# A change to a kernel

A Trainium2 kernel in raw Bass. Each change is traced through the code before it is run; then its result is given, and at the end why.

## The inputs

From the reference program:

~~~python
D_MODEL = 1024
BATCH = 1
SEQ = 256
DEPTH = 1
HEAD_DIM = 64
ROPE_THETA = 500000.0
LN_EPS = 1e-5
NSA_HEADS = 8
NSA_KV_HEADS = 2
CMP_LEN = 32
CMP_STRIDE = 16
CMP_HIDDEN = 128
SEL_BLOCK = 64
SEL_COUNT = 16
WINDOW = 512
NSA_Q_CHUNK = 64
FORCE_BONUS = 1e4
DSA_HEADS = 4
IDX_HEADS = 8
IDX_DIM = 32
DSA_TOPK_MAX = 256
DSA_Q_CHUNK = 128
MEM_HEADS = 4
MEM_LEN = 256
PEER_HEADS = 8
PEER_N_KEYS = 128
PEER_KEY_DIM = 256
PEER_TOPK = 16
PEER_CHUNK = 128
PEER_N_EXPERTS = PEER_N_KEYS * PEER_N_KEYS
DEEPNORM_ALPHA = (2.0 * DEPTH) ** 0.25
DEEPNORM_BETA = (8.0 * DEPTH) ** -0.25
IN_SPLITS = (
    NSA_HEADS * HEAD_DIM,
    6 * NSA_KV_HEADS * HEAD_DIM,
    3 * NSA_HEADS,
    DSA_HEADS * HEAD_DIM,
    2 * HEAD_DIM,
    IDX_HEADS * IDX_DIM,
    IDX_DIM,
    IDX_HEADS,
    MEM_HEADS * HEAD_DIM,
)
IN_WIDTH = sum(IN_SPLITS)
kernel_name = 'hybrid_nsa_dsa_mem_peer_deepnorm'
_drawn_inputs = setup_inputs
def setup_inputs(seed: int = 0) -> dict:
    key = jax.random.key(seed)
    ks = jax.random.split(key, 24)
    f32 = jnp.float32
    d = HEAD_DIM
    nrm = lambda k, shape, s: jax.random.normal(k, shape, f32) * s
    x = nrm(ks[0], (BATCH, SEQ, D_MODEL), 1.0)
    mem = nrm(ks[1], (BATCH, MEM_LEN, D_MODEL), 1.0)
    start = jax.random.randint(ks[2], (BATCH, 1), 0, 2048)
    positions = (start + jnp.arange(SEQ)[None, :]).astype(jnp.int32)
    half = PEER_KEY_DIM // 2
    return {
        'x': x,
        'mem': mem,
        'positions': positions,
        'w_in': nrm(ks[3], (DEPTH, D_MODEL, IN_WIDTH), D_MODEL ** -0.5),
        'nsa_pe_k': nrm(ks[4], (DEPTH, CMP_LEN, d), 0.1),
        'nsa_pe_v': nrm(ks[5], (DEPTH, CMP_LEN, d), 0.1),
        'nsa_cmp_w1_k': nrm(ks[6], (DEPTH, CMP_LEN * d, CMP_HIDDEN), (CMP_LEN * d) ** -0.5),
        'nsa_cmp_w2_k': nrm(ks[7], (DEPTH, CMP_HIDDEN, d), CMP_HIDDEN ** -0.5),
        'nsa_cmp_w1_v': nrm(ks[8], (DEPTH, CMP_LEN * d, CMP_HIDDEN), (CMP_LEN * d) ** -0.5),
        'nsa_cmp_w2_v': nrm(ks[9], (DEPTH, CMP_HIDDEN, d), CMP_HIDDEN ** -0.5),
        'w_mem_kv': nrm(ks[10], (DEPTH, D_MODEL, 2 * MEM_HEADS * d), D_MODEL ** -0.5),
        'w_out': nrm(ks[11], (DEPTH, D_MODEL, D_MODEL), D_MODEL ** -0.5 * DEEPNORM_BETA),
        'ln1_g': 1.0 + nrm(ks[12], (DEPTH, D_MODEL), 0.02),
        'ln1_b': nrm(ks[13], (DEPTH, D_MODEL), 0.02),
        'peer_w_query': nrm(ks[14], (DEPTH, D_MODEL, PEER_HEADS * PEER_KEY_DIM), D_MODEL ** -0.5),
        'peer_sub_keys_1': nrm(ks[15], (DEPTH, PEER_N_KEYS, half), half ** -0.5),
        'peer_sub_keys_2': nrm(ks[16], (DEPTH, PEER_N_KEYS, half), half ** -0.5),
        'peer_u': nrm(ks[17], (DEPTH, PEER_N_EXPERTS, D_MODEL), D_MODEL ** -0.5),
        'peer_v': nrm(ks[18], (DEPTH, PEER_N_EXPERTS, D_MODEL), DEEPNORM_BETA),
        'ln2_g': 1.0 + nrm(ks[19], (DEPTH, D_MODEL), 0.02),
        'ln2_b': nrm(ks[20], (DEPTH, D_MODEL), 0.02),
    }
def setup_inputs(seed=0):
    import zlib
    import numpy as np
    out = dict(_drawn_inputs(seed))
    spreads = {}
    factors = {'nsa_pe_k': 6.483, 'ln2_g': 2.842, 'ln2_b': 2.949}
    for name, (base, spread) in spreads.items():
        noise = np.random.default_rng([zlib.crc32(name.encode()), seed]).standard_normal(out[name].shape)
        drawn = base * np.exp(spread * noise) if base else spread * noise
        out[name] = jnp.asarray(drawn.astype(out[name].dtype))
    for name, factor in factors.items():
        out[name] = (out[name] * factor).astype(out[name].dtype)
    return out
~~~

## The kernel

This version passes the check below. Parts that the changes do not touch are left out, as marked.

~~~python
from contextlib import ExitStack
import numpy as np
import concourse.bass as bass
import concourse.mybir as mybir
F32 = mybir.dt.float32
F32R = mybir.dt.float32r
I32 = mybir.dt.int32
U32 = mybir.dt.uint32
ALU = mybir.AluOpType
ACT = mybir.ActivationFunctionType
AX_X = mybir.AxisListType.X
P = 128
D = 1024
S = 256
T = S // P
KD = D // P
HD = 64
SCALE = HD ** -0.5
CMP_LEN, CMP_STRIDE = 32, 16
NC = (S - CMP_LEN) // CMP_STRIDE + 1
LP = CMP_LEN * HD // P
MEM = 256
TOPK_DSA = min(256, S // 4)
IDX_H, IDX_D = 8, 32
PH = 8
NK = 128
TK = 16
ALPHA = 2.0 ** 0.25
EPS = 1e-5
NEG = -1e38
# ... lines 31 to 38 stand in the diff
C_VC, C_VS, C_VW, C_VD, C_GATE, C_IW = 1504, 1632, 1760, 1888, 1952, 1976
C_ALL = 1984
N64 = 19
N32 = 9
CHUNKS = [(0, 512), (512, 512), (1024, 512), (1536, C_ALL - 1536)]
NQ, KS, KW, DQ, KDD, IQ, IK, KC, VC = 0, 4, 5, 6, 8, 9, 11, 12, 14
SLOTS = 16
COUNT = [TK // (i + 1) for i in range(TK)]
OFF = [sum(COUNT[:i]) for i in range(TK)]
NCAND = sum(COUNT)
RUNS = []
for _i in range(TK):
# ... lines 51 to 54 left out
K_ID, K_IOTA, K_TRI, K_CB, K_FREQ = 0, 128, 256, 512, 512 + T * NC
# ... lines 56 to 76 left out
A_XT = 16384
A_S = A_XT + 2048
# ... lines 79 to 84 left out
A_I = A_V + 512
A_R = A_I + 512
A_ALL = 32768
def peer_layer_kernel(nc, x, xT, memT, positions, w_tok, w_memq, w_memk, w_memv, w1k, w1v, w2k, w2v, peT,
                      w_out, ln1, wqa, wqb, subk, uT, pv, ln2, consts, out):
    with ExitStack() as ctx:
        def sb(name, shape, dt=F32):
            return ctx.enter_context(nc.sbuf_tensor(name, shape, dt))
        def sem(name):
            return ctx.enter_context(nc.semaphore(name))
        arena = sb("arena", [P, A_ALL])
        slab_at = nc.sbuf_base
        slab = sb("slab", [P, 4 * 4096 + 128])
        raw = slab[:, 0:8192].rearrange("p (b a n) -> p b a n", b=RB, a=2)
        lo = nc.alloc_sbuf_tensor_at("lo", [P, RB, 2, 1024], F32R, offset=slab_at)
        hi = nc.alloc_sbuf_tensor_at("hi", [P, 2, 2, 1024], F32R, offset=slab_at + 4 * 8320)
        x1hl = nc.alloc_sbuf_tensor_at("x1hl", [P, KD, 2, S], F32R, offset=slab_at + 4 * 12416)
        xs = sb("xs", [P, T, D])
        ahl = sb("ahl", [P, 2, 2, S], F32R)
        gel = sb("gel", [P, 2, S])
        oh = slab[:, 4096:6144].rearrange("p (b a q n) -> p b a q n", b=2, a=2, q=4)
        kc = slab[:, 6144:6144 + K_ALL]
        sm = slab[:, 6144 + K_ALL:8320]
        n2 = sb("n2", [P, 2, 4])
        lnst = sb("lnst", [P, T, 8])
        pos_i = sb("pos_i", [P, T], I32)
        ps = ctx.enter_context(nc.psum_tensor("ps", [P, 8, 512], F32))
        def ar(at, n):
            return arena[:, at:at + n]
        ident = kc[:, K_ID:K_ID + P]
        iota = kc[:, K_IOTA:K_IOTA + P]
        at = [0]
        def small(n):
# ... lines 118 to 134 left out
        slotT = small(3 * S).rearrange("p (a t) -> p a t", a=3)
# ... lines 136 to 156 left out
        TT = ar(A_TT, SLOTS * S).rearrange("p (s t) -> p s t", s=SLOTS)
        xb = ar(A_X, 2048).rearrange("p (b j n) -> p b j n", b=2, j=4)
        PT = ar(A_PT, 2048).rearrange("p (b j n) -> p b j n", b=2, j=4)
# ... lines 160 to 168 left out
        pcp = ar(CX + 920, 256).rearrange("p (h b) -> p h b", h=8)
        score = oh[:, 0, 0, :, :].rearrange("p a b -> p (a b)").rearrange("p (t s) -> p t s", t=T)
        dbias = oh[:, 0, 1, :, :].rearrange("p a b -> p (a b)").rearrange("p (t s) -> p t s", t=T)
        rl = PT
        pcT = ar(CX + 1176, 256).rearrange("p (g t) -> p g t", g=2)
        top8 = gcoef[:, 0:8]
        x1T = ar(A_XT, 2048).rearrange("p (k t) -> p k t", k=KD)
        wq_sb = [ar(A_WQA, 8192).rearrange("p (k n) -> p k n", k=KD),
                 ar(A_WQB, 8192).rearrange("p (k n) -> p k n", k=KD)]
        sc = ar(A_S, 4096).rearrange("p (t b n) -> p t b n", t=T, b=2 * PH)
        qT = ar(A_QT, 512).rearrange("p (b t) -> p b t", b=2)
        V = ar(A_V, 512).rearrange("p (t b k) -> p t b k", t=T, b=2 * PH)
        IX = ar(A_I, 512).bitcast(U32).rearrange("p (t b k) -> p t b k", t=T, b=2 * PH)
        IF = ar(A_R, 256).rearrange("p (b k) -> p b k", b=2 * PH)
        cand = ar(A_R + 256, PH * NCAND).rearrange("p (h c) -> p h c", h=PH)
        cande = ar(A_R + 656, PH * NCAND).rearrange("p (h c) -> p h c", h=PH)
        tv = ar(A_R + 1056, 128).rearrange("p (h k) -> p h k", h=PH)
# ... lines 186 to 193 stand in the diff
        G = arena[:, :].rearrange("p (c t) -> p c t", c=NK)
        ln2_sb = ar(0, 2048).rearrange("p (a n) -> p a n", a=2)
        l_const, l_pos, l_pe, l_x = sem("l_const"), sem("l_pos"), sem("l_pe"), sem("l_x")
        l_xT, l_mT, l_wmk, l_wmv, l_wmq = (sem(n) for n in ("l_xT", "l_mT", "l_wmk", "l_wmv", "l_wmq"))
        l_w = [sem(f"l_wtok{n}") for n in range(len(CHUNKS))]
        l_w1, l_w2, l_wo, l_ln1 = sem("l_w1"), sem("l_w2"), sem("l_wo"), sem("l_ln1")
        l_wqa, l_wqb, l_sk, l_ln2 = sem("l_wqa"), sem("l_wqb"), sem("l_sk"), sem("l_ln2")
        pe_proj, h_saved = sem("pe_proj"), sem("h_saved")
        pe_memp, mem_saved = sem("pe_memp"), sem("mem_saved")
        dve_chain = sem("dve_chain")
        ang_ready, trig = sem("ang_ready"), sem("trig")
        roped = sem("roped")
        gate_exp = sem("gate_exp")
        pe_tr, tr_saved = sem("pe_tr"), sem("tr_saved")
        flat_ready, pe_hid, hid_act = sem("flat_ready"), sem("pe_hid"), sem("hid_act")
        pad_zero, pe_kv, kv_saved = sem("pad_zero"), sem("pe_kv"), sem("kv_saved")
        pe_idx, relu_done, idx_read = sem("pe_idx"), sem("relu_done"), sem("idx_read")
        pe_cs, cx_ready, cx_exp, cp_ready = sem("pe_cs"), sem("cx_ready"), sem("cx_exp"), sem("cp_ready")
        pe_cT, cT_saved = sem("pe_cT"), sem("cT_saved")
        pe_s, neg_ready, exp_done, prob_ready = sem("pe_s"), sem("neg_ready"), sem("exp_done"), sem("prob_ready")
        pe_pT, pT_saved, pe_pv = sem("pe_pT"), sem("pT_saved"), sem("pe_pv")
        o_saved, pe_oT, oT_saved, pe_mix = sem("o_saved"), sem("pe_oT"), sem("oT_saved"), sem("pe_mix")
        centred, squared, var_ready, rooted = sem("centred"), sem("squared"), sem("var_ready"), sem("rooted")
        x1_ready, pe_xT, xT_saved, x1_split = sem("x1_ready"), sem("pe_xT"), sem("xT_saved"), sem("x1_split")
        pe_q, q_saved, pe_sk, sk_saved = sem("pe_q"), sem("q_saved"), sem("pe_sk"), sem("sk_saved")
        g_shift, g_exp, route_ready = sem("g_shift"), sem("g_exp"), sem("route_ready")
# ... lines 220 to 225 stand in the diff
        pe_h, gelu_done, gated, a_hi, a_lo, pe_y = (sem(n) for n in ("pe_h", "gelu_done", "gated", "a_hi", "a_lo", "pe_y"))
        y_ready, stored = sem("y_ready"), sem("stored")
        KINDS = [("sel", 0), ("sel", 1), ("win", 0), ("win", 1), ("mem", 0), ("dsa", 0)]
        GROUPS = [(t, k, g) for t in range(T) for k, g in KINDS]
        def width(t, k):
            return MEM if k == "mem" else P * (t + 1)
        def place(j):
# ... lines 233 to 238 stand in the diff
            sp.dma_start(xT_sb, xT).then_inc(l_xT, 16)
            for n, (c0, w) in enumerate(CHUNKS):
                sp.dma_start(w_t[:, :, c0:c0 + w], w_tok[:, :, c0:c0 + w]).then_inc(l_w[n], 16)
            sp.dma_start(w_mq, w_memq).then_inc(l_wmq, 16)
            sp.dma_start(memT_sb, memT).then_inc(l_mT, 16)
            sp.dma_start(w_mk, w_memk).then_inc(l_wmk, 16)
            sp.dma_start(w_mv, w_memv).then_inc(l_wmv, 16)
            sp.dma_start(w1[:, 0], w1k).then_inc(l_w1, 16)
            sp.dma_start(w1[:, 1], w1v).then_inc(l_w1, 16)
            sp.dma_start(w_o, w_out).then_inc(l_wo, 16)
            sp.wait_ge(pe_proj, T * len(CHUNKS))
            sp.dma_start(wq_sb[0], wqa).then_inc(l_wqa, 16)
            sp.wait_ge(pe_hid, 2)
            sp.dma_start(ln_sb, ln1.partition_broadcast(P)).then_inc(l_ln1, 16)
# ... lines 253 to 273 stand in the diff
            sp.wait_ge(stored, 16 * T)
        @block.gpsimd
        def _(pool):
            pool.dma_start(kc[:, :], consts).then_inc(l_const, 16)
            pool.dma_start(pos_i[:, :], positions).then_inc(l_pos, 16)
            pool.dma_start(pe_sb, peT).then_inc(l_pe, 16)
            pool.dma_start(w2k_sb, w2k).then_inc(l_w2, 16)
            pool.dma_start(w2v_sb, w2v).then_inc(l_w2, 16)
            pool.dma_start(subk_sb, subk).then_inc(l_sk, 16)
# ... lines 283 to 293 stand in the diff
                    if not first:
                        pool.wait_ge(pe_g, i * 2 + (b - 1))
                    pool.wait_ge(n2_ready, i * 2 + (b + 1))
                    pool.sem_inc(n2_seen, 1)
                    for q in range(POOL_HOT):
                        ins = nc.gpsimd.tensor_scalar(oh[:, b, 0, q, :], iota, n2[:, b, q:q + 1], None, ALU.is_equal)
                    ins.then_inc(oh2_ready, 1)
            pool.wait_ge(rT_saved, T)
            onehots(0, True)
# ... lines 303 to 311 stand in the diff
            def mm(o, lhsT, rhs, start, stop):
                return nc.tensor.matmul(o, lhsT, rhs, start=start, stop=stop, skip_group_check=True)
            pe.wait_ge(l_xT, 16)
            for t in range(T):
                for n, (c0, w) in enumerate(CHUNKS):
                    pe.wait_ge(l_w[n], 16)
                    for k in range(KD):
                        last = mm(ps[:, t * 4 + n, 0:w], xT_sb[:, k, t * P:(t + 1) * P], w_t[:, k, c0:c0 + w],
                                  k == 0, k == KD - 1)
                    last.then_inc(pe_proj, 1)
# ... lines 322 to 326 left out
            for m in range(6):
                a, b = m // 2, m % 2
                for k in range(KD):
# ... lines 330 to 335 left out
                    last = mm(ps[:, m, 0:S], *ops, k == 0, k == KD - 1)
                last.then_inc(pe_memp, 1)
# ... lines 338 to 342 left out
            for t in range(T):
                pe.wait_ge(roped, t + 1)
                for s, (kind, c0) in enumerate(src):
                    a = h[:, t, c0:c0 + P] if kind == "h" else dup[:, t, c0:c0 + P]
                    last = nc.tensor.transpose(ps[:, t * 4 + s // 4, (s % 4) * P:(s % 4 + 1) * P], a, ident)
                    if s % 4 == 3:
                        last.then_inc(pe_tr, 1)
            pe.wait_ge(l_w1, 32)
            pe.wait_ge(tr_saved, 8)
            for a in range(2):
                pe.wait_ge(flat_ready, a + 1)
                for l in range(LP):
                    last = mm(ps[:, a, 0:2 * NC], w1[:, a, l, :],
                              flat[:, a, l, :, :].rearrange("p g b -> p (g b)"), l == 0, l == LP - 1)
                last.then_inc(pe_hid, 1)
            pe.wait_ge(l_w2, 32)
            pe.wait_ge(hid_act, 3)
            mm(ps[:, 2, 0:2 * NC], w2k_sb, ghk[:, 0:2 * NC], True, True).then_inc(pe_kv, 1)
# ... lines 361 to 364 left out
            for t in range(T):
# ... lines 366 to 368 left out
                for i in range(IDX_H):
                    r = slice(32 * (i % 4), 32 * (i % 4) + 32)
                    last = mm(ps[:, i % 4, (i // 4) * S:(i // 4) * S + w],
                              TT[r, IQ + i // 4, t * P:(t + 1) * P], TT[r, IK, 0:w], i < 4, True)
                last.then_inc(pe_idx, 1)
            def cmp_scores(t):
                for hh in range(8):
                    g, j = hh // 4, hh % 4
                    last = mm(ps[:, 4 + g, j * 16:j * 16 + NC], TT[64 * g:64 * g + 64, NQ + j, t * P:(t + 1) * P],
                              kcT[64 * g:64 * g + 64, 0:NC], j == 0, True)
                last.then_inc(pe_cs, 1)
            def cmp_out(t):
                pe.wait_ge(cp_ready, t + 1)
                for g in range(2):
                    last = nc.tensor.transpose(ps[:, 4 + g, 0:P],
# ... lines 384 to 389 left out
            def scores(n):
# ... lines 391 to 397 left out
                for j in range(4):
# ... lines 399 to 409 left out
                    last = mm(ps[:, 2 * (n % 2) + pl // 2, (pl % 2) * S:(pl % 2) * S + w], *ops, pl % 2 == 0, True)
                last.then_inc(pe_s, 1)
            def turn(n):
# ... lines 413 to 417 left out
                for j in range(4):
                    for b in range(nb):
                        q = j * nb + b
                        last = nc.tensor.transpose(ps[:, 4 + q // 4, (q % 4) * P:(q % 4 + 1) * P],
                                                   xb[:, n % 2, j, b * P:(b + 1) * P], ident)
                last.then_inc(pe_pT, 1)
            def outputs(n):
# ... lines 425 to 427 left out
                for j in range(4):
                    for b in range(nb):
# ... lines 430 to 442 left out
                        last = mm(o, PT[:, n % 2, j, b * P:(b + 1) * P], v,
# ... lines 444 to 463 left out
            for t in range(T):
# ... lines 465 to 467 left out
                for k in range(KD):
                    last = nc.tensor.transpose(ps[:, 2 * t + k // 4, (k % 4) * P:(k % 4 + 1) * P],
                                               ocs[t][:, k * P:(k + 1) * P], ident)
                last.then_inc(pe_oT, 1)
            pe.wait_ge(l_wo, 16)
            for t in range(T):
                pe.wait_ge(oT_saved, t + 1)
                for half in range(2):
                    for k in range(KD):
                        last = mm(ps[:, 4 + 2 * t + half, :], oT[:, k, t * P:(t + 1) * P],
                                  w_o[:, k, half * 512:(half + 1) * 512], k == 0, k == KD - 1)
                last.then_inc(pe_mix, 1)
            for t in range(T):
                pe.wait_ge(x1_ready, t + 1)
                for k in range(KD):
                    last = nc.tensor.transpose(ps[:, 2 * t + k // 4, (k % 4) * P:(k % 4 + 1) * P],
                                               xs[:, t, k * P:(k + 1) * P], ident)
                last.then_inc(pe_xT, 1)
# ... lines 486 to 488 left out
            def subkey_scores(b):
# ... lines 490 to 492 left out
                for t in range(T):
                    last = mm(ps[:, 6 + b % 2, t * P:(t + 1) * P], qT[:, b % 2, t * P:(t + 1) * P],
                              subk_sb[:, b % 2, :], t == 0, True)
                last.then_inc(pe_sk, 1)
            for b in range(2 * PH):
                if b == PH:
                    pe.wait_ge(l_wqb, 16)
                if b >= 2:
                    pe.wait_ge(q_saved, b - 1)
                for k in range(KD):
                    last = mm(ps[:, 4 + b % 2, 0:S], wq_sb[b // PH][:, k, (b % PH) * P:(b % PH + 1) * P],
                              x1T[:, k, :], k == 0, k == KD - 1)
                last.then_inc(pe_q, 1)
# ... lines 506 to 515 stand in the diff
                    pe.wait_ge(oh_ready, i * 2 + (b + 1))
# ... lines 517 to 522 stand in the diff
                    last.then_inc(pe_g, 1)
# ... lines 524 to 540 stand in the diff
                for t in range(T):
                    vs = ((0, hi[:, b % 2, 1, :]), (0, lo[:, b % RB, 1, :]), (1, hi[:, b % 2, 1, :]))
                    for m, (part, v) in enumerate(vs):
                        for half in range(2):
# ... lines 545 to 560 stand in the diff
            act.wait_ge(ang_ready, 1)
            nc.scalar.activation(sinv, turns, ACT.Sin).then_inc(trig, 1)
            nc.scalar.activation(cosv, ang, ACT.Sin).then_inc(trig, 1)
            for t in range(T):
                for n, (c0, w) in enumerate(CHUNKS):
                    act.wait_ge(pe_proj, t * 4 + n + 1)
                    nc.scalar.copy(h[:, t, c0:c0 + w], ps[:, t * 4 + n, 0:w]).then_inc(h_saved, 1)
                nc.scalar.activation(gate[:, t, :, :].rearrange("p h b -> p (h b)"),
                                     ps[:, t * 4 + 3, C_GATE - 1536:C_GATE - 1536 + 24], ACT.Exp, scale=-1.0
                                     ).then_inc(gate_exp, 1)
            for m in range(6):
                act.wait_ge(pe_memp, m + 1)
                nc.scalar.copy(mq[:, m // 2, m % 2, :], ps[:, m, 0:S]).then_inc(mem_saved, 1)
            for t in range(T):
                for q in range(4):
                    act.wait_ge(pe_tr, t * 4 + q + 1)
                    v = ps[:, t * 4 + q, :].rearrange("p (s n) -> p s n", s=4)
                    if q < 3:
                        nc.scalar.copy(TT[:, 4 * q:4 * q + 4, t * P:(t + 1) * P], v).then_inc(tr_saved, 1)
                    else:
                        nc.scalar.copy(TT[0:64, 12:16, t * P:(t + 1) * P], v[0:64])
                        if t == 0:
                            nc.scalar.copy(TT[64:128, 12:16, 0:P - 1], v[64:128, :, 1:P]).then_inc(tr_saved, 1)
                        else:
                            nc.scalar.copy(TT[64:128, 12:16, P - 1:2 * P - 1], v[64:128]).then_inc(tr_saved, 1)
            act.wait_ge(pad_zero, 1)
            act.wait_ge(pe_hid, 1)
            nc.scalar.activation(ghk[:, 0:2 * NC], ps[:, 0, 0:2 * NC], ACT.Gelu).then_inc(hid_act, 1)
            act.wait_ge(pe_hid, 2)
            for g in range(2):
                nc.scalar.activation(ghv[:, g, :, 0:NC],
                                     ps[:, 1, g * NC:(g + 1) * NC].unsqueeze(1).to_broadcast([P, 4, NC]),
                                     ACT.Gelu).then_inc(hid_act, 1)
            for t in range(T):
# ... lines 595 to 598 left out
                for i in range(IDX_H):
                    nc.scalar.activation(rl[:, i // 4, i % 4, 0:w],
                                         ps[:, i % 4, (i // 4) * S:(i // 4) * S + w], ACT.Relu).then_inc(relu_done, 1)
            def cmp_exp(t):
                act.wait_ge(cx_ready, t + 1)
                nc.scalar.activation(pc, pc, ACT.Exp, scale=SCALE).then_inc(cx_exp, 1)
            def save_o(t):
                act.wait_ge(pe_pv, (t + 1) * len(KINDS))
                for half in range(2):
                    nc.scalar.copy(ocs[t][:, half * 512:(half + 1) * 512], ps[:, 6 + half, :]).then_inc(o_saved, 1)
            act.wait_ge(idx_read, 16)
            for n, (t, k, g) in enumerate(GROUPS):
# ... lines 611 to 621 left out
                if n % len(KINDS) == 0:
                    act.wait_ge(pe_cT, t + 1)
                    nc.scalar.copy(pcT, ps[:, 4:6, 0:P]).then_inc(cT_saved, 1)
# ... lines 625 to 631 left out
            for t in range(T):
                act.wait_ge(pe_oT, t + 1)
                nc.scalar.copy(oT[:, :, t * P:(t + 1) * P],
                               bank2(t).rearrange("p (k n) -> p k n", k=KD)).then_inc(oT_saved, 1)
# ... lines 636 to 643 left out
            for t in range(T):
                act.wait_ge(pe_xT, t + 1)
                nc.scalar.copy(x1T[:, :, t * P:(t + 1) * P],
                               bank2(t).rearrange("p (k n) -> p k n", k=KD)).then_inc(xT_saved, 1)
            def save_scores(b):
                act.wait_ge(pe_sk, b + 1)
                nc.scalar.copy(sc[:, :, b, :], ps[:, 6 + b % 2, 0:S].rearrange("p (t n) -> p t n", t=T)
                               ).then_inc(sk_saved, 1)
            for b in range(2 * PH):
                act.wait_ge(pe_q, b + 1)
                if b >= 2:
                    act.wait_ge(pe_sk, b - 1)
                nc.scalar.copy(qT[:, b % 2, :], ps[:, 4 + b % 2, 0:S]).then_inc(q_saved, 1)
# ... lines 657 to 701 stand in the diff
        def _(dve):
            v = nc.vector
            count = [0]
            def did(ins):
                count[0] += 1
                ins.then_inc(dve_chain, 1)
            def settle():
                dve.wait_ge(dve_chain, count[0])
# ... lines 710 to 713 left out
            for t in range(T):
                did(v.tensor_scalar(ang[:, t, :], kc[:, K_FREQ:K_FREQ + 12], posf[:, t:t + 1], None, ALU.mult))
            settle()
            did(v.tensor_scalar(turns, ang, 1.0 / (2 * np.pi), MAGIC, ALU.mult, ALU.add))
# ... lines 718 to 733 left out
            v.tensor_scalar(turns, turns, 0.0, None, ALU.add).then_inc(ang_ready, 1)
# ... lines 735 to 779 left out
            for a in range(2):
                s0 = KC if a == 0 else VC
                for g in range(2):
                    src = bass.AP(TT.tensor, TT[:, s0 + g, :].offset, [list(TT.ap[0]), [2, LP], [CMP_STRIDE, NC]])
                    ins = v.tensor_tensor(flat[:, a, :, g, :], src,
# ... lines 785 to 790 left out
            for g in range(2):
                for j in range(4):
                    r = slice(32 * j, 32 * j + 32)
                    ins = v.tensor_copy(vbd[r, g, j, :], ps[r, 3 + g, 0:HD])
# ... lines 795 to 865 left out
            def normalise(n):
# ... lines 867 to 876 left out
                for j in range(4):
                    ins = v.tensor_scalar(xb[:, n % 2, j, 0:w], xb[:, n % 2, j, 0:w],
# ... lines 879 to 896 left out
            def norm(n, t, param):
# ... lines 898 to 903 left out
                v.tensor_scalar(xs[:, t, :], xs[:, t, :], st[:, 1:2], None, ALU.subtract).then_inc(centred, 1)
                dve.wait_ge(squared, n * T + t + 1)
                v.tensor_scalar(st[:, 3:4], st[:, 2:3], 1.0 / D, EPS, ALU.mult, ALU.add).then_inc(var_ready, 1)
# ... lines 907 to 920 left out
            v.tensor_copy(x1hl[:, :, 0, :], x1T).then_inc(x1_split, 1)
            dve.wait_ge(x1_split, 1)
            v.tensor_tensor(x1hl[:, :, 1, :], x1T, x1hl[:, :, 0, :].bitcast(F32), ALU.subtract).then_inc(x1_split, 1)
# ... lines 924 to 938 left out
            for t in range(T):
# ... lines 940 to 945 left out
                did(v.tensor_scalar(i1, i1, float(NK), None, ALU.mult))
                settle()
                for r0, r, c in RUNS:
                    sl = slice(OFF[r0], OFF[r0] + r * c)
                    for o, a1, a2 in ((cand, v1, v2), (cande, i1, i2)):
                        did(v.tensor_tensor(o[:, :, sl].rearrange("p h (r c) -> p h r c", r=r),
                                            a1[:, :, r0:r0 + r].unsqueeze(3).to_broadcast([P, PH, r, c]),
# ... lines 953 to 959 stand in the diff
                did(v.tensor_tensor(eqv, tf.rearrange("p h k -> p (h k)").unsqueeze(2).to_broadcast([P, PH * TK, NCAND]),
                                    kc[:, K_IOTA:K_IOTA + NCAND].unsqueeze(1).to_broadcast([P, PH * TK, NCAND]),
                                    ALU.is_equal))
# ... lines 963 to 990 stand in the diff
                        dve.wait_ge(pe_g, i * 2 + (b - 1))
                    for q in range(4):
                        tok = bass.ds(i * 8 + (b * 4 + q), 1)
                        if q >= POOL_HOT:
                            v.tensor_scalar(oh[:, b, 0, q, :], iota, slotT[:, 1, tok], None, ALU.is_equal)
# ... lines 996 to 1032 stand in the diff
                norm(1, t, ln2_sb)
def kernel(**inputs):
    import concourse.bacc as _bacc
    from concourse.bass_utils import run_bass_kernel_spmd as _run
    a = {k: np.ascontiguousarray(v) for k, v in inputs.items()}
    def rows(w):
# ... lines 1039 to 1041 left out
    nq, kv, gt, dq, dkv, iq, ik, iwt, mqw = np.split(w, ends[:-1], axis=1)
    nq = nq.reshape(D, 2, 4, HD).transpose(0, 2, 1, 3).reshape(D, 512)
    kv = kv.reshape(D, 6, 128)
    tok = np.concatenate([nq, kv[:, 0], kv[:, 2], kv[:, 4], dq, dkv[:, :HD], iq, ik,
# ... lines 1046 to 1073 left out
~~~

## The check

Each version is built for the chip and then run in the instruction-level simulator with its race detector on. The run must end, and the outputs must be finite and agree with the reference within bounds. A version can fail by a data race, a semaphore race, a deadlock, NaN or inf, wrong values, a read of memory that it has not written, or a refusal by the build. The simulator fills memory that was never written with NaN and refuses most reads of bytes that still belong to an earlier tile. The race detector takes semaphore waits and drains, with what follows from them, as order. Queue order serves between TensorE's matmuls and transposes, except in the row-tile case below; on another engine it does not order a compute instruction's write after an earlier compute instruction's read, whatever the distance. It also counts as data races, when nothing orders them, two engines on one PSUM bank and 32-partition quadrant, reads included; two matmuls from different row tiles of one tiling mode into one bank and quadrant; and two Pool instructions in which different Q7 cores both read or both write the same 16 partitions, the cores being counted from each operand's start partition. A wait on an engine's compute instruction covers its earlier compute instructions. Most reads of SBUF or PSUM bytes last written under another tensor's name are refused, padding included.

## Change 1, to the kernel above

~~~diff
--- before.py
+++ after.py
@@ -31,8 +31,11 @@
 TAKEN = -3e38
 TWO_PI = (6.28125, 0.0019350051879882812, 2 * np.pi - 6.28125 - 0.0019350051879882812)
 PI_IN = 3.1415925
+NPRE = 24
 POOL_HOT = 2
 RB = 4
+NP = NPRE // RB
+NM = NK // RB - NP
 MAGIC = 1.5 * 2 ** 23
 C_NQ, C_KC, C_KS, C_KW, C_DQ, C_KD = 0, 512, 640, 768, 896, 1152
 C_IQ, C_IK = 1216, 1472
@@ -186,8 +189,8 @@
         ti = ar(A_R + 1184, 128).bitcast(U32).rearrange("p (h k) -> p h k", h=PH)
         junk = ar(A_H, 2048).rearrange("p (t n) -> p t n", t=T)
         tf = ar(A_R + 1312, 128).rearrange("p (h k) -> p h k", h=PH)
-        ex = ar(A_R + 1440, 384).rearrange("p (a s) -> p a s", a=3)
-        te = ar(A_R + 1824, 128).rearrange("p (h k) -> p h k", h=PH)
+        ex = ar(A_S, 768).rearrange("p (t a s) -> p t a s", t=T, a=3)
+        te = ar(A_S + 768, 256).rearrange("p (t h k) -> p t h k", t=T, h=PH)
         gs = ar(A_R + 1952, 16)
         eq = ar(A_R + 1968, PH * TK * NCAND)
         assert A_R + 1968 + PH * TK * NCAND <= A_ALL
@@ -220,6 +223,8 @@
         pe_rT, rT_saved = sem("pe_rT"), sem("rT_saved")
         n2_ready, n2_seen, oh2_ready = sem("n2_ready"), sem("n2_seen"), sem("oh2_ready")
         oh_ready, pe_g, g_saved = sem("oh_ready"), sem("pe_g"), sem("g_saved")
+        pu_in = [sem(f"pu_in{b}") for b in range(RB)]
+        pu_hi, pu_lo, pe_ph, pre_gelu, pre_gated = (sem(n) for n in ("pu_hi", "pu_lo", "pe_ph", "pre_gelu", "pre_gated"))
         u_in = [sem(f"u_in{b}") for b in range(RB)]
         v_in = [sem(f"v_in{b}") for b in range(RB)]
         u_hi, u_lo, v_hi, v_lo = sem("u_hi"), sem("u_lo"), sem("v_hi"), sem("v_lo")
@@ -233,6 +238,8 @@
             return (j % 2) * 2 + j // 2
         def bank2(b):
             return ps[:, 2 * b:2 * b + 2, :].rearrange("p a n -> p (a n)")
+        def pre(buffers, b):
+            return buffers[:, b // 2, b % 2, :]
         block = ctx.enter_context(nc.Block())
         @block.sync
         def _(sp):
@@ -253,21 +260,40 @@
             sp.wait_ge(pe_mix, 2)
             sp.dma_start(wq_sb[1], wqb).then_inc(l_wqb, 16)
             sp.wait_ge(pe_memp, 6)
-            def load(i, b, first):
+            def load_pre(i, first):
+                for b in range(RB):
+                    if not first:
+                        sp.wait_ge(pe_ph, i * RB + (b - RB + 1))
+                    sp.dma_start(pre(raw, b), uT[bass.ds(i * RB + b, 1)].rearrange("o p n -> (o p) n")
+                                 ).then_inc(pu_in[b], 16)
+            def load_u(j, b, first):
                 if not first:
-                    sp.wait_ge(pe_h, i * RB + (b - RB + 1))
-                c = bass.ds(i * RB + b, 1)
-                sp.dma_start(raw[:, b, 0, :], uT[c].rearrange("o p n -> (o p) n")).then_inc(u_in[b], 16)
+                    sp.wait_ge(pe_h, j * RB + (b - RB + 1))
+                sp.dma_start(raw[:, b, 0, :], uT[bass.ds(j * RB + (NPRE + b), 1)].rearrange("o p n -> (o p) n")
+                             ).then_inc(u_in[b], 16)
+            def load_v(i, b, first):
                 if not first:
                     sp.wait_ge(pe_y, i * RB + (b - RB + 1))
-                sp.dma_start(raw[:, b, 1, :], pv[c].rearrange("o p n -> (o p) n")).then_inc(v_in[b], 16)
+                sp.dma_start(raw[:, b, 1, :], pv[bass.ds(i * RB + b, 1)].rearrange("o p n -> (o p) n")
+                             ).then_inc(v_in[b], 16)
+            load_pre(0, True)
+            with sp.Fori(1, NP) as i:
+                load_pre(i, False)
+            sp.wait_ge(pe_ph, NPRE)
+            load_v(0, 0, True)
+            load_v(0, 1, True)
+            sp.wait_ge(pe_g, 2 * (S // 8))
+            load_v(0, 2, True)
+            load_v(0, 3, True)
             for b in range(RB):
-                if b == 2:
-                    sp.wait_ge(pe_g, 2 * (S // 8))
-                load(0, b, True)
-            with sp.Fori(1, NK // RB) as i:
+                load_u(0, b, True)
+            with sp.Fori(1, NP + 1) as i:
                 for b in range(RB):
-                    load(i, b, False)
+                    load_v(i, b, False)
+            with sp.Fori(1, NM) as j:
+                for b in range(RB):
+                    load_u(j, b, False)
+                    load_v(j + NP, b, False)
             for t in range(T):
                 sp.wait_ge(y_ready, t + 1)
                 sp.dma_start(out[t * P:(t + 1) * P, :], xs[:, t, :]).then_inc(stored, 16)
@@ -283,11 +309,15 @@
             pool.dma_start(xs[:, :, :], x).then_inc(l_x, 16)
             def chunk(i):
                 for b in range(2):
-                    c = i * 2 + b
-                    pool.wait_ge(gelu_done, c + 1)
+                    pool.wait_ge(gelu_done, i * 2 + (b + 1))
                     nc.gpsimd.tensor_tensor(out=gel[:, b, :], in0=gel[:, b, :],
-                                            in1=G[:, bass.ds(c, 1), :].rearrange("p o t -> p (o t)"),
+                                            in1=G[:, bass.ds(i * 2 + (NPRE + b), 1), :].rearrange("p o t -> p (o t)"),
                                             op=ALU.mult).then_inc(gated, 1)
+            with pool.Fori(0, NP) as i:
+                for b in range(RB):
+                    pool.wait_ge(pu_hi, i * RB + (b + 1))
+                    nc.gpsimd.tensor_tensor(out=pre(lo, b), in0=pre(raw, b), in1=pre(hi, b).bitcast(F32),
+                                            op=ALU.subtract).then_inc(pu_lo, 1)
             def onehots(i, first):
                 for b in range(2):
                     nc.gpsimd.tensor_copy(n2[:, b, :], slotT[:, 1, bass.ds(i * 8 + b * 4, 4)]).then_inc(n2_ready, 1)
@@ -303,9 +333,10 @@
             with pool.Fori(1, S // 8) as i:
                 onehots(i, False)
             pool.wait_ge(g_saved, 2 * (S // 8))
-            with pool.Fori(0, NK // 2) as i:
+            with pool.Fori(0, (NK - NPRE) // 2) as i:
                 chunk(i)
-            pool.wait_ge(gated, NK)
+            pool.wait_ge(gated, NK - NPRE)
+            pool.wait_ge(a_lo, NPRE)
             pool.dma_start(ln2_sb, ln2.partition_broadcast(P)).then_inc(l_ln2, 16)
         @block.tensor
         def _(pe):
@@ -506,10 +537,28 @@
                 if b >= 1:
                     subkey_scores(b - 1)
             subkey_scores(2 * PH - 1)
+            def products(b, u_hi_, u_lo_):
+                for k in range(KD):
+                    ks = slice(k * P, (k + 1) * P)
+                    ws = ((u_hi_[:, ks], 0), (u_hi_[:, ks], 1), (u_lo_[:, ks], 0))
+                    for m, (w, part) in enumerate(ws):
+                        last = mm(ps[:, b % 2, 0:S], w, x1hl[:, k, part, :], k == 0 and m == 0,
+                                  k == KD - 1 and m == 2)
+                return last
+            def ahead(i, first):
+                for b in range(RB):
+                    pe.wait_ge(pu_lo, i * RB + (b + 1))
+                    if not first or b >= 2:
+                        pe.wait_ge(pre_gelu, i * RB + (b - 1))
+                    products(b, pre(hi, b), pre(lo, b)).then_inc(pe_ph, 1)
+            pe.wait_ge(x1_split, 2)
+            ahead(0, True)
+            with pe.Fori(1, NP) as i:
+                ahead(i, False)
             for t in range(T):
                 pe.wait_ge(route_ready, t + 1)
                 for a in range(3):
-                    last = nc.tensor.transpose(ps[:, t, a * P:(a + 1) * P], ex[:, a, :], ident)
+                    last = nc.tensor.transpose(ps[:, 2 + t, a * P:(a + 1) * P], ex[:, t, a, :], ident)
                 last.then_inc(pe_rT, 1)
             def gates(i, first):
                 for b in range(2):
@@ -517,6 +566,7 @@
                     pe.wait_ge(oh2_ready, i * 2 + (b + 1))
                     if not first:
                         pe.wait_ge(g_saved, i * 2 + (b - 1))
+                        pe.wait_ge(pre_gated, i * 2 + (b - 1))
                     for q in range(4):
                         last = mm(ps[:, 2 + b, q * P:(q + 1) * P], oh[:, b, 0, q, :], oh[:, b, 1, q, :],
                                   q == 0, True)
@@ -524,17 +574,11 @@
             gates(0, True)
             with pe.Fori(1, S // 8) as i:
                 gates(i, False)
-            def expert_in(i, b, first):
-                pe.wait_ge(u_lo, i * RB + (b + 1))
+            def expert_in(j, b, first):
+                pe.wait_ge(u_lo, j * RB + (b + 1))
                 if not first:
-                    pe.wait_ge(gelu_done, i * RB + (b - 1))
-                for k in range(KD):
-                    ks = slice(k * P, (k + 1) * P)
-                    ws = ((hi[:, b % 2, 0, ks], 0), (hi[:, b % 2, 0, ks], 1), (lo[:, b % RB, 0, ks], 0))
-                    for m, (w, part) in enumerate(ws):
-                        last = mm(ps[:, b % 2, 0:S], w, x1hl[:, k, part, :], k == 0 and m == 0,
-                                  k == KD - 1 and m == 2)
-                last.then_inc(pe_h, 1)
+                    pe.wait_ge(gelu_done, j * RB + (b - 1))
+                products(b, hi[:, b % 2, 0, :], lo[:, b, 0, :]).then_inc(pe_h, 1)
             def expert_out(i, b, first, final):
                 pe.wait_ge(v_lo, i * RB + (b + 1))
                 pe.wait_ge(a_lo, i * RB + (b + 1))
@@ -545,16 +589,21 @@
                             last = mm(ps[:, 4 + 2 * t + half, :], ahl[:, b % 2, part, t * P:(t + 1) * P],
                                       v[:, half * 512:(half + 1) * 512], first and m == 0, final and m == 2)
                 last.then_inc(pe_y, 1)
-            pe.wait_ge(rT_saved, 2)
-            pe.wait_ge(x1_split, 2)
+            pe.wait_ge(pre_gelu, NPRE)
+            for b in range(RB):
+                expert_out(0, b, b == 0, False)
+            with pe.Fori(1, NP - 1) as i:
+                for b in range(RB):
+                    expert_out(i, b, False, False)
+            for b in range(RB - 1):
+                expert_out(NP - 1, b, False, False)
             for b in range(RB):
                 expert_in(0, b, b < 2)
-                if b:
-                    expert_out(0, b - 1, b == 1, False)
-            with pe.Fori(1, NK // RB) as i:
+                expert_out(NP, b - 1, False, False)
+            with pe.Fori(1, NM) as j:
                 for b in range(RB):
-                    expert_in(i, b, False)
-                    expert_out(i, b - 1, False, False)
+                    expert_in(j, b, False)
+                    expert_out(j + NP, b - 1, False, False)
             expert_out(NK // RB - 1, RB - 1, False, True)
         @block.scalar
         def _(act):
@@ -657,45 +706,71 @@
                 if b >= 1:
                     save_scores(b - 1)
             save_scores(2 * PH - 1)
+            def split_pre(i, b, first):
+                act.wait_ge(pu_in[b], (i + 1) * 16)
+                if not first:
+                    act.wait_ge(pe_ph, i * RB + (b - RB + 1))
+                nc.scalar.copy(pre(hi, b), pre(raw, b)).then_inc(pu_hi, 1)
+            def gelu_pre(i, b):
+                act.wait_ge(pe_ph, i * RB + (b + 1))
+                nc.scalar.activation(G[:, bass.ds(i * RB + b, 1), :].rearrange("p o t -> p (o t)"),
+                                     ps[:, b % 2, 0:S], ACT.Gelu).then_inc(pre_gelu, 1)
+            for b in range(RB):
+                split_pre(0, b, True)
+                if b >= 2:
+                    gelu_pre(0, b - 2)
+            with act.Fori(1, NP) as i:
+                for b in range(RB):
+                    split_pre(i, b, False)
+                    gelu_pre(i, b - 2)
+            gelu_pre(NP - 1, RB - 2)
+            gelu_pre(NP - 1, RB - 1)
             for t in range(T):
                 act.wait_ge(g_shift, t + 1)
-                nc.scalar.activation(te, te, ACT.Exp).then_inc(g_exp, 1)
+                nc.scalar.activation(te[:, t], te[:, t], ACT.Exp).then_inc(g_exp, 1)
+            for t in range(T):
                 act.wait_ge(pe_rT, t + 1)
                 nc.scalar.copy(slotT[:, :, t * P:(t + 1) * P],
-                               ps[:, t, 0:3 * P].rearrange("p (a n) -> p a n", a=3)).then_inc(rT_saved, 1)
+                               ps[:, 2 + t, 0:3 * P].rearrange("p (a n) -> p a n", a=3)).then_inc(rT_saved, 1)
             def save_gates(i):
                 for b in range(2):
                     act.wait_ge(pe_g, i * 2 + (b + 1))
-                    nc.scalar.copy(G[:, :, bass.ds(i * 8 + b * 4, 4)].rearrange("p c q -> p q c"),
-                                   ps[:, 2 + b, :].rearrange("p (q c) -> p q c", q=4)).then_inc(g_saved, 1)
+                    nc.scalar.copy(G[:, NPRE:NK, bass.ds(i * 8 + b * 4, 4)].rearrange("p c q -> p q c"),
+                                   ps[:, 2 + b, :].rearrange("p (q c) -> p q c", q=4)[:, :, NPRE:NK]
+                                   ).then_inc(g_saved, 1)
             with act.Fori(0, S // 8) as i:
                 save_gates(i)
-            def u_split(i, b, first):
-                act.wait_ge(u_in[b], (i + 1) * 16)
+            def u_split(j, b, first):
+                act.wait_ge(u_in[b], (j + 1) * 16)
                 if not first:
-                    act.wait_ge(pe_h, i * RB + (b - 1))
+                    act.wait_ge(pe_h, j * RB + (b - 1))
                 nc.scalar.copy(hi[:, b % 2, 0, :], raw[:, b, 0, :]).then_inc(u_hi, 1)
             def v_split(i, b, first):
                 act.wait_ge(v_in[b], (i + 1) * 16)
                 if not first:
                     act.wait_ge(pe_y, i * RB + (b - 1))
                 nc.scalar.copy(hi[:, b % 2, 1, :], raw[:, b, 1, :]).then_inc(v_hi, 1)
-            def gelu(i, b, first):
-                act.wait_ge(pe_h, i * RB + (b + 1))
+            def gelu(j, b, first):
+                act.wait_ge(pe_h, j * RB + (b + 1))
                 if not first:
-                    act.wait_ge(a_lo, i * RB + (b - 1))
+                    act.wait_ge(a_lo, j * RB + (NPRE + b - 1))
                 nc.scalar.activation(gel[:, b % 2, :], ps[:, b % 2, 0:S], ACT.Gelu).then_inc(gelu_done, 1)
+            for b in range(RB):
+                v_split(0, b, b < 2)
+            with act.Fori(1, NP) as i:
+                for b in range(RB):
+                    v_split(i, b, False)
             for b in range(RB):
                 u_split(0, b, b < 2)
                 if b:
                     gelu(0, b - 1, b - 1 < 2)
-                v_split(0, b, b < 2)
-            with act.Fori(1, NK // RB) as i:
+                v_split(NP, b, False)
+            with act.Fori(1, NM) as j:
                 for b in range(RB):
-                    u_split(i, b, False)
-                    gelu(i, b - 1, False)
-                    v_split(i, b, False)
-            gelu(NK // RB - 1, RB - 1, False)
+                    u_split(j, b, False)
+                    gelu(j, b - 1, False)
+                    v_split(j + NP, b, False)
+            gelu(NM - 1, RB - 1, False)
             for t in range(T):
                 norm(1, t)
         @block.vector
@@ -953,7 +1028,7 @@
                                             a2[:, :, 0:c].unsqueeze(2).to_broadcast([P, PH, r, c]), ALU.add))
                 settle()
                 top16([(tv[:, hh, :], ti[:, hh, :], cand[:, hh, :]) for hh in range(PH)])
-                v.tensor_tensor(te, tv, tv[:, :, 0:1].to_broadcast([P, PH, TK]), ALU.subtract).then_inc(g_shift, 1)
+                v.tensor_tensor(te[:, t], tv, tv[:, :, 0:1].to_broadcast([P, PH, TK]), ALU.subtract).then_inc(g_shift, 1)
                 did(v.tensor_copy(tf, ti))
                 settle()
                 eqv = eq.rearrange("p (m c) -> p m c", c=NCAND)
@@ -963,28 +1038,33 @@
                 settle()
                 eqh = eq.rearrange("p (h k c) -> p h k c", h=PH, k=TK)
                 did(v.tensor_tensor(eqh, eqh, cande.unsqueeze(2).to_broadcast([P, PH, TK, NCAND]), ALU.mult))
-                if t:
-                    dve.wait_ge(pe_rT, t)
                 settle()
                 tfl = tf.rearrange("p h k -> p (h k)")
                 did(v.tensor_reduce(tfl, eqv, AX_X, ALU.add))
                 settle()
-                did(v.tensor_scalar(ex[:, 0, :], tfl, 1.0 / NK, -(NK - 1) / (2.0 * NK), ALU.mult, ALU.add))
-                settle()
-                did(v.tensor_scalar(ex[:, 0, :], ex[:, 0, :], MAGIC, None, ALU.add))
-                settle()
-                did(v.tensor_scalar(ex[:, 0, :], ex[:, 0, :], -MAGIC, None, ALU.add))
-                settle()
-                did(v.scalar_tensor_tensor(out=ex[:, 1, :], in0=ex[:, 0, :], scalar=-float(NK), in1=tfl,
+                did(v.tensor_scalar(ex[:, t, 0, :], tfl, 1.0 / NK, -(NK - 1) / (2.0 * NK), ALU.mult, ALU.add))
+                settle()
+                did(v.tensor_scalar(ex[:, t, 0, :], ex[:, t, 0, :], MAGIC, None, ALU.add))
+                settle()
+                did(v.tensor_scalar(ex[:, t, 0, :], ex[:, t, 0, :], -MAGIC, None, ALU.add))
+                settle()
+                did(v.scalar_tensor_tensor(out=ex[:, t, 1, :], in0=ex[:, t, 0, :], scalar=-float(NK), in1=tfl,
                                            op0=ALU.mult, op1=ALU.add))
+            settle()
+            for t in range(T):
                 dve.wait_ge(g_exp, t + 1)
-                did(v.tensor_reduce(gs[:, 0:PH], te, AX_X, ALU.add))
+                did(v.tensor_reduce(gs[:, 0:PH], te[:, t], AX_X, ALU.add))
                 settle()
                 did(v.reciprocal(gs[:, PH:2 * PH], gs[:, 0:PH]))
                 settle()
-                v.tensor_tensor(ex[:, 2, :].rearrange("p (h k) -> p h k", h=PH), te,
+                v.tensor_tensor(ex[:, t, 2, :].rearrange("p (h k) -> p h k", h=PH), te[:, t],
                                 gs[:, PH:2 * PH].unsqueeze(2).to_broadcast([P, PH, TK]), ALU.mult
                                 ).then_inc(route_ready, 1)
+            def gate_ahead(i, b):
+                dve.wait_ge(pe_g, i * 2 + (b + 1))
+                g = G[:, 0:NPRE, bass.ds(i * 8 + b * 4, 4)]
+                v.tensor_tensor(g, ps[:, 2 + b % 2, :].rearrange("p (q c) -> p c q", q=4)[:, 0:NPRE, :], g, ALU.mult
+                                ).then_inc(pre_gated, 1)
             def onehots(i, first):
                 for b in range(2):
                     if not first:
@@ -996,37 +1076,53 @@
                         ins = v.tensor_scalar(oh[:, b, 1, q, :], iota, slotT[:, 0, tok], slotT[:, 2, tok],
                                               ALU.is_equal, ALU.mult)
                     ins.then_inc(oh_ready, 1)
+                    if not (first and b == 0):
+                        gate_ahead(i, b - 1)
             dve.wait_ge(rT_saved, T)
             onehots(0, True)
             with dve.Fori(1, S // 8) as i:
                 onehots(i, False)
-            def u_rest(i, b):
-                dve.wait_ge(u_hi, i * RB + (b + 1))
+            gate_ahead(S // 8 - 1, 1)
+            def u_rest(j, b):
+                dve.wait_ge(u_hi, j * RB + (b + 1))
                 v.tensor_tensor(lo[:, b, 0, :], raw[:, b, 0, :], hi[:, b % 2, 0, :].bitcast(F32),
                                 ALU.subtract).then_inc(u_lo, 1)
             def v_rest(i, b):
                 dve.wait_ge(v_hi, i * RB + (b + 1))
                 v.tensor_tensor(lo[:, b, 1, :], raw[:, b, 1, :], hi[:, b % 2, 1, :].bitcast(F32),
                                 ALU.subtract).then_inc(v_lo, 1)
-            def a_split(i, b, first):
-                dve.wait_ge(gated, i * RB + (b + 1))
+            def split(i, b, a):
+                v.tensor_copy(ahl[:, b % 2, 0, :], a).then_inc(a_hi, 1)
+                dve.wait_ge(a_hi, i * RB + (b + 1))
+                v.tensor_tensor(ahl[:, b % 2, 1, :], a, ahl[:, b % 2, 0, :].bitcast(F32),
+                                ALU.subtract).then_inc(a_lo, 1)
+            def a_split_pre(i, b, first):
                 if not first:
                     dve.wait_ge(pe_y, i * RB + (b - 1))
-                v.tensor_copy(ahl[:, b % 2, 0, :], gel[:, b % 2, :]).then_inc(a_hi, 1)
-                dve.wait_ge(a_hi, i * RB + (b + 1))
-                v.tensor_tensor(ahl[:, b % 2, 1, :], gel[:, b % 2, :], ahl[:, b % 2, 0, :].bitcast(F32),
-                                ALU.subtract).then_inc(a_lo, 1)
+                split(i, b, G[:, bass.ds(i * RB + b, 1), :].rearrange("p o t -> p (o t)"))
+            def a_split(j, b):
+                dve.wait_ge(gated, j * RB + (b + 1))
+                dve.wait_ge(pe_y, j * RB + (NPRE + b - 1))
+                split(j + NP, b, gel[:, b % 2, :])
+            dve.wait_ge(pre_gated, 2 * (S // 8))
+            for b in range(RB):
+                a_split_pre(0, b, b < 2)
+                v_rest(0, b)
+            with dve.Fori(1, NP) as i:
+                for b in range(RB):
+                    a_split_pre(i, b, False)
+                    v_rest(i, b)
             for b in range(RB):
                 u_rest(0, b)
                 if b:
-                    a_split(0, b - 1, b - 1 < 2)
-                v_rest(0, b)
-            with dve.Fori(1, NK // RB) as i:
+                    a_split(0, b - 1)
+                v_rest(NP, b)
+            with dve.Fori(1, NM) as j:
                 for b in range(RB):
-                    u_rest(i, b)
-                    a_split(i, b - 1, False)
-                    v_rest(i, b)
-            a_split(NK // RB - 1, RB - 1, False)
+                    u_rest(j, b)
+                    a_split(j, b - 1)
+                    v_rest(j + NP, b)
+            a_split(NM - 1, RB - 1)
             dve.wait_ge(l_ln2, 16)
             dve.wait_ge(pe_y, NK)
             for t in range(T):
~~~

### Trace

1. The hunks in order.
- Constants: NPRE=24, NP=6, NM=32-6=26.
- `ex` and `te` move to `A_S` (over `sc`) and gain a t index.
- New semaphores `pu_in[0..3]`, `pu_hi`, `pu_lo`, `pe_ph`, `pre_gelu`, `pre_gated`; helper `pre(buf,b)=buf[:, b//2, b%2, :]`.
- SP: `load_pre` for chunks 0..23 into `raw[:,0:2]`, then separate `load_u` and `load_v`.
- Pool: `chunk` shifted by 24, new `pu_lo` subtract, `ln2` load also waits `a_lo>=24`.
- PE: `ahead` into banks 0/1, route transposes into banks 2+t, `gates` waits `pre_gated`, expert loops re-split.
- ACT: `split_pre`, `gelu_pre` (writes `G[:,0:24]`), `save_gates` limited to columns 24:128 of each q in banks 2/3.
- DVE: `ex`/`te` per t, `pe_rT` wait removed, `gate_ahead` reads banks 2/3, `a_split_pre`.

2. Slab layout, in floats. `raw` is 0..8192 with 2048 per b. `pre(raw,0..3)` is 0..4096; `oh` is 4096..6144, `kc` starts at 6144 and `sm` ends at 8320. The pre loads avoid `oh`, `kc` and `sm`. `lo` aliases `raw` at the same offsets; `hi` is 8320..12416 and `pre(hi,0..3)` fills it. The first `load_pre` follows `sp.wait_ge(pe_memp, 6)` as the old loads of b=0,1 did, and covers the same 0..4096.

3. Pre pipeline, chunk c=4i+b. Load of c waits `pe_ph>=c-3`, meaning the products of c-4 have finished reading `pre(lo,b)`; for c=4 that is 1, for c=23 it is 20. `split_pre` waits `pu_in[b]>=16(i+1)` and the same `pe_ph`. Pool waits `pu_hi>=c+1`; PE waits `pu_lo>=c+1` and `pre_gelu>=c-1`, freeing bank c%2. Does ACT deadlock? Its order is split 0,1,2, gelu 0, split 3, gelu 1, split 4 (`pe_ph>=1`), gelu 2. Products of 2 need `pre_gelu>=1`, posted earlier. At i=1, b=0, `gelu_pre(1,-2)` is chunk 2, bank (-2)%2=0, wait `pe_ph>=3`, consistent. Totals reach 24. Each `pu_in[b]` has one DMA in flight, since the next waits on PE through ACT's wait on it.

4. Does `gelu_pre` overwrite live arena data? `G[:,0:24]` is arena 0..6144, below `A_XT`=16384 and the routing area above it. `A_WQA` and `A_WQB` are defined in lines left out. `gelu_pre` waits `pe_ph`, which follows all `pe_q` matmuls on PE, so the query weights are consumed either way. Banks 0/1 were last read by ACT's `x1T` copies; `pu_lo` follows `pu_hi`, a later ACT instruction, which covers them.

5. `ex`/`te` at `A_S`=18432..19456 overlay `sc`, whose t=0 part is 18432..20480. `te[:,0]` and `ex[:,0]` are written after the t=0 `top16`; t=1 scores lie at 20480 and up, untouched. The DVE reads of `sc` are in lines left out. With `ex` per t, the removed `pe_rT` wait has no overwrite left to guard. ACT posts `g_exp` only after the pre loop, which needs nothing from DVE beyond `x1_split`, so `dve.wait_ge(g_exp, t+1)` is met. In the second loop, t=1's `tensor_reduce(gs[:,0:PH])` follows a `settle()` after the t=0 reciprocal. The t=1 reciprocal writes `gs[:,PH:2*PH]`, which the t=0 `route_ready` instruction read; that one increments `route_ready` only, but `settle()` waits on the later t=1 reduce, and a wait on an engine's compute instruction covers its earlier compute instructions.

6. Route transposes into banks 2 and 3 are copied by ACT (`rT_saved`); `gates(0)` waits `oh_ready`, posted after `dve.wait_ge(rT_saved, T)`. The overwrite is ordered.

7. Readers of banks 2/3 during the gates loop, group n=2i+b. PE writes `ps[:, 2+b]` and increments `pe_g` to n+1. ACT: `act.wait_ge(pe_g, i*2+(b+1))`, then copies `ps[:, 2+b, :]...[:, :, NPRE:NK]` and increments `g_saved`. DVE: `gate_ahead` has `dve.wait_ge(pe_g, i*2+(b+1))`, then reads `ps[:, 2+b%2, :]...[:, 0:NPRE, :]`. Both span all 128 partitions, hence all four quadrants of the same bank.

8. Does anything order these two reads? Group 0: DVE runs `onehots` b=0 (`oh_ready`=1), b=1 (`oh_ready`=2), then `gate_ahead(0,0)` with only `pe_g>=1`. ACT's `save_gates(0)`, b=0, also waits only `pe_g>=1`. DVE's knowledge at that point: `rT_saved>=2` covers ACT up to the `slotT` copies, which precede `save_gates`; `pe_g>=1` comes from `gates(0, True)`, which skips the `g_saved` wait. ACT's knowledge: `pe_g>=1` follows `oh_ready>=1`, which precedes `gate_ahead`. Neither read is ordered before the other. Middle, group 31 (i=15,b=1; DVE call `gate_ahead(16,-1)`, bank 3): `pe_g>=32` implies `g_saved>=30` and `pre_gated>=30`, covering groups up to 29 only. Last, `gate_ahead(31,1)`, group 63: `pe_g>=64` implies only counts of 62. The gap repeats on all 64 groups. The Trainium skill, page "PSUM — Partial Sum Buffer", states that a ScalarE read and a VectorE read of one bank and quadrant collide even on disjoint columns, and the check counts such a pair as a data race. This is a PSUM bank conflict.

9. Does the build refuse `gate_ahead` first? It has one PSUM input and one SBUF input, both from partition 0, shape [128,24,4], fp32, output in SBUF in place. That is within the one-PSUM-input rule. `gate_ahead(i,-1)` gives the column start 8i-4, in range for i>=1. Its `G` reads follow `gelu_pre` through `rT_saved`. The Pool subtract touches SBUF only, all operands from partition 0. Five plus four new semaphores are small against the 256 on the core, of which some are reserved.

10. Later phases, briefly. `load_v(0,0)` and `load_v(0,1)` write 1024..2048 and 3072..4096 after `pe_ph>=24`; the loads over `oh`/`kc` wait `pe_g>=64`. SP's v loop i=1..6 needs `pe_y` up to 24 for chunk 27 (`4*6+0`); PE posts `pe_y`=24 at `expert_out(6,-1)` after `expert_in(0,0)`, whose u load was already issued. Chunk 24's `a_split(0,0)` waits `gated>=1` and `pe_y>=23`. `gelu(j,b)` for chunk 26 waits `a_lo>=25`, chunk 24's split. `pe_y` totals 4+16+3+4+100+1=128. `first` is set only on chunk 0, banks 4..7. The `ln2` load over arena 0..2048 waits `a_lo>=24`, after the last `G[:,0:24]` read. These counts agree.

11. Weighing. The pre pipeline, the relocation of `ex`/`te` and the expert loops close on printed waits, apart from the `sc` reads in unprinted lines. The ACT copy and the DVE `gate_ahead` read of bank 2 after `pe_g>=1` have no semaphore between them on any schedule. The forecast is a data race, a PSUM bank conflict at gate group 0, reported before the expert phase.

Verdict before the run: it fails with a data race (chance of passing: 4 in 100).

### Result

The version failed with a data race.

~~~text
PsumBankConflict: PSUM bank conflict (core 0): Activation READ(ps) and the earlier DVE READ(ps) both use PSUM bank 2, partitions 0-31, and nothing orders them: the earlier instruction is DVE instruction #641 and engine Activation is only synchronized with DVE instructions through #634.
Prior Instruction I-3486 : DVE TensorTensor wait:S[pe_g]>=1 out=[dt.float32@arena_set:[[32768, 128], [256, 24], [1, 4]]] in=[dt.float32@ps_set+1024:[[4096, 128], [1, 24], [128, 4]], dt.float32@arena_set:[[32768, 128], [256, 24], [1, 4]]] op=AluOpType.mult  update:S[pre_gated]++1
Current Instruction I-2365 : ACT TensorCopy out=[dt.float32@arena_set:R[Activation_tmp_2372][[32768, 128], [1, 4], [256, 104]]] in=[dt.float32@ps_set+1048:[[4096, 128], [128, 4], [1, 104]]]  update:S[g_saved]++1
~~~

## Trying a fix

Step 8 found this fault. DVE #641 in the message is `gate_ahead(0, 0)`, released by `pe_g>=1`; the Activation copy is group 0 of `save_gates`, known only through DVE #634. A repair can order the two bank readers in every group; a DVE wait on `g_saved` does.

~~~diff
--- before.py
+++ after.py
@@ -1062,5 +1062,5 @@
                                 ).then_inc(route_ready, 1)
             def gate_ahead(i, b):
-                dve.wait_ge(pe_g, i * 2 + (b + 1))
+                dve.wait_ge(g_saved, i * 2 + (b + 1))
                 g = G[:, 0:NPRE, bass.ds(i * 8 + b * 4, 4)]
                 v.tensor_tensor(g, ps[:, 2 + b % 2, :].rearrange("p (q c) -> p c q", q=4)[:, 0:NPRE, :], g, ALU.mult
~~~

For group n, DVE now waits `g_saved>=n+1`, which follows ACT's read and, through it, `pe_g>=n+1`. PE refills that bank only after `pre_gated>=n+1`, so ACT's next read of it follows DVE's. No cycle arises: `oh_ready` for group n is posted before `gate_ahead` of n, and ACT needs only `pe_g`. The last wait is 64, which equals the total. The remaining risk is a fault in the expert phase, not reached before; its printed counts close. Chance of passing: 87 in 100.

The patched version passed the check.

The run confirms that the wait on `g_saved` orders the two bank reads and that no later fault shows in the check; it was not run on a chip. The patch cures the fault and keeps the change. It gives up the freedom of DVE to read a gate bank before ACT does. PE's wait on `g_saved` in `gates` now follows from `pre_gated`. A wait on `pre_gated` in `save_gates` is another place to mend, untested.

## Why change 1 failed

The rule is the check's, and the Trainium skill, page "PSUM — Partial Sum Buffer", agrees: two engines on one bank and quadrant collide, reads against reads and disjoint columns included, giving an error status and wrong data. A chip would be harmed whenever the two reads overlap (not run). Before the change ACT was the only reader of these banks in this loop, and PE's wait on `g_saved` kept the next write behind it.

The trace in hindsight. Step 8 decided it, and the failing run bore it out. Step 10's "`pe_y` up to 24 for chunk 27 (`4*6+0`)" holds when recounted, as `6*4+(3-4+1)`=24, and so does its total of 128. Step 9's "Five plus four new semaphores" matches, and its reading that the build does not refuse `gate_ahead` is borne out, since the failing version ran. Steps 4 and 5 rested on left-out lines (`A_WQA`, `A_WQB`, the `sc` reads); the patched version keeps `gelu_pre` and the `A_S` placement as they were and passed, so the check found no fault in either.

To carry over. When a change adds a second engine that reads or writes a PSUM bank and 32-partition quadrant, even on disjoint columns, check that waits order the two accesses, directly or through another engine; waiting on the matmul's semaphore in both orders each after the matmul but not against the other.
